# A change to a kernel

A Trainium2 kernel in Tile. Each change is traced through the code before it is run; then its result is given, and at the end why.

## The inputs

From the reference program:

~~~python
D_MODEL = 1024
BATCH = 1
SEQ = 1024
DEPTH = 2
CHUNK = 64
N_MIXERS = 2
EPS = 1e-6
GM_BLOCK = 128
GM_HEADS = 8
GM_WIDTH = 2 * D_MODEL
GM_HEAD_DIM = GM_WIDTH // GM_HEADS
HG_EXPAND = 128
HG_HEADS = D_MODEL // HG_EXPAND
HG_KEY = HG_EXPAND
HG_VAL = D_MODEL // HG_HEADS
FFN_HIDDEN = 2816
CONV_WIDTH = 3
N_A = (DEPTH + 1) // 2
N_B = DEPTH // 2
kernel_name = "hybrid_gmlp_hgrn2_convffn_adaln"
_drawn_inputs = setup_inputs
def setup_inputs(seed: int = 0) -> dict:
    key = jax.random.key(seed)
    ks = jax.random.split(key, 20)
    nrm = jax.random.normal
    f32 = jnp.float32
    D, F2 = D_MODEL, 2 * FFN_HIDDEN
    return {
        "x": nrm(ks[0], (BATCH, SEQ, D), f32),
        "c": nrm(ks[1], (BATCH, D), f32),
        "gm_w_in": nrm(ks[2], (N_A, D, 2 * GM_WIDTH), f32) * D ** -0.5,
        "gm_ln_g": 1.0 + 0.02 * nrm(ks[3], (N_A, GM_WIDTH), f32),
        "gm_ln_b": 0.02 * nrm(ks[4], (N_A, GM_WIDTH), f32),
        "gm_w_s": nrm(ks[5], (N_A, GM_HEADS, GM_BLOCK, GM_BLOCK), f32) * GM_BLOCK ** -0.5,
        "gm_b_s": 1.0 + 0.1 * nrm(ks[6], (N_A, GM_HEADS, GM_BLOCK), f32),
        "gm_w_out": nrm(ks[7], (N_A, GM_WIDTH, D), f32) * GM_WIDTH ** -0.5,
        "hg_w_in": nrm(ks[8], (N_B, D, 4 * D), f32) * D ** -0.5,
        "hg_lb": 0.5 * nrm(ks[9], (N_B, D), f32),
        "hg_gn_g": 1.0 + 0.02 * nrm(ks[10], (N_B, D), f32),
        "hg_w_out": nrm(ks[11], (N_B, D, D), f32) * D ** -0.5,
        "ffn_w_up": nrm(ks[12], (DEPTH, D, F2), f32) * D ** -0.5,
        "ffn_conv_w": nrm(ks[13], (DEPTH, CONV_WIDTH, F2), f32) * CONV_WIDTH ** -0.5,
        "ffn_conv_b": 0.02 * nrm(ks[14], (DEPTH, F2), f32),
        "ffn_w_down": nrm(ks[15], (DEPTH, FFN_HIDDEN, D), f32) * FFN_HIDDEN ** -0.5,
        "norm_g": 1.0 + 0.02 * nrm(ks[16], (DEPTH, 2, D), f32),
        "ada_w": nrm(ks[17], (DEPTH, D, 6 * D), f32) * D ** -0.5,
        "ada_b": 0.02 * nrm(ks[18], (DEPTH, 6 * D), f32),
        "final_g": 1.0 + 0.02 * nrm(ks[19], (D,), f32),
    }
def setup_inputs(seed=0):
    import zlib
    import numpy as np
    out = dict(_drawn_inputs(seed))
    spreads = {}
    factors = {'gm_ln_g': 17.845,
     'gm_ln_b': 17.808,
     'hg_gn_g': 103.918,
     'ffn_conv_b': 21.807,
     'final_g': 24.319,
     'gm_b_s': 2.735}
    for name, (base, spread) in spreads.items():
        noise = np.random.default_rng([zlib.crc32(name.encode()), seed]).standard_normal(out[name].shape)
        drawn = base * np.exp(spread * noise) if base else spread * noise
        out[name] = __import__('jax').numpy.asarray(drawn.astype(out[name].dtype))
    for name, factor in factors.items():
        out[name] = (out[name] * factor).astype(out[name].dtype)
    return out
~~~

## The kernel

This version passes the check below. Parts that the changes do not touch are left out, as marked.

~~~python
from contextlib import ExitStack
import numpy as np
import concourse.bass as bass
from concourse import mybir
F32 = mybir.dt.float32
F32R = mybir.dt.float32r
I32 = mybir.dt.int32
AF = mybir.ActivationFunctionType
ALU = mybir.AluOpType
P = 128
D = 1024
KT = D // P
T = 1024
HT = T // 2
# ... lines 15 to 24 left out
MASKS = ("even", "odd", 2, 4, 8, 16)
# ... lines 26 to 28 left out
PADW = 2
# ... lines 30 to 51 left out
        self.slots = slots
        self.i = 0
    def next(self):
        s = self.slots[self.i % len(self.slots)]
        self.i += 1
        return s
# ... lines 58 to 62 left out
class Life:
    def __init__(self, key, n, dtype=F32, cell=None, ap=None):
        self.key, self.n, self.dtype, self.cell, self.tile = key, n, dtype, cell, ap
        self.begun = cell is None or ap is not None
    def ap(self):
        if self.tile is None:
            self.tile = self.cell.new(self.dtype)
        return self.tile
class View:
    def __init__(self, life, o=0, n=512):
        self.life, self.o, self.n = life, o, n
        self.rg = (life.key, o, o + n)
    @property
    def f(self):
        x = self.life.ap()[:, self.o:self.o + self.n]
        return x.bitcast(F32) if self.life.dtype == F32R else x
    @property
    def r(self):
        assert self.life.dtype == F32R
        return self.life.ap()[:, self.o:self.o + self.n]
class Plan:
# ... lines 84 to 112 left out
        for sa, sb in sorted(left):
# ... lines 114 to 120 left out
    def op(self, eng, dur, fn, *preds, pr=0, r=(), w=(), port=False):
        i = len(self.ops)
        ps = {p for p in preds if p is not None}
        for v, write in [(v, False) for v in r] + [(v, True) for v in w]:
            if isinstance(v, View):
                if not v.life.begun:
                    v.life.begun = True
                    ps.update(self._touch(i, (v.life.key, 0, v.life.n), True))
                v = v.rg
            ps.update(self._touch(i, v, write or v[0].startswith("pb")))
        ps.discard(i)
        self.ops.append((eng, dur, fn, list(ps), pr, port))
        return i
    def emit(self):
# ... lines 135 to 148 left out
        while len(order) < n:
# ... lines 150 to 157 left out
            t, _, i = best
            eng, dur, fn, _, _, pt = self.ops[i]
# ... lines 160 to 172 left out
        for _, _, i in sorted(order):
# ... lines 174 to 177 left out
        pool = ctx.enter_context(tc.tile_pool(name="sb", bufs=1))
# ... lines 179 to 181 left out
def trunk(tc, a, pool, psum, dram):
    nc = tc.nc
    V, S, G, PE = nc.vector, nc.scalar, nc.gpsimd, nc.tensor
    prm = pool.tile([P, NPARAM], F32, name="prm")
    xT = pool.tile([P, KT, T], F32, name="xT")
    ncells = {(t, kt, hf): Cell(pool, f"n{t}{kt}{hf}", HT) for t in range(2) for kt in range(KT) for hf in range(2)}
# ... lines 188 to 232 left out
    class Stream:
# ... lines 234 to 240 left out
        def fetch(self):
            key, src = order[self.loaded]
# ... lines 243 to 277 left out
    def hn(t, kt, sl):
        hf = sl.start // HT
# ... lines 280 to 288 left out
        V.tensor_tensor(out=lo, in0=src, in1=hi.bitcast(F32), op=ALU.subtract)
# ... lines 290 to 296 left out
        V.scalar_tensor_tensor(out=raw, in0=raw, scalar=1.0, in1=condr, op0=ALU.mult, op1=ALU.mult,
                               accum_out=mod[:, m:m + 1])
# ... lines 299 to 302 left out
        V.tensor_tensor(out=v, in0=v, in1=cols(pc("ada_b", l * 48, 48)), op=ALU.add)
# ... lines 304 to 319 left out
        mul, add = ALU.mult, ALU.add
# ... lines 321 to 396 left out
        V.scalar_tensor_tensor(out=xT[:, d, hs], in0=ps, scalar=gate(d), in1=xT[:, d, hs],
                               op0=ALU.mult, op1=ALU.add)
# ... lines 399 to 402 left out
    def plan_stats(pl, nm, add, ps, rb, pr, before=(), part=0):
# ... lines 404 to 418 left out
        for kt in kts:
# ... lines 420 to 432 left out
    def vpanel_mm(ps, p, tb, kt, first, last, part=(0, 1, 2)):
# ... lines 434 to 439 left out
        V.bn_stats(out=bst[:, tb, p, :], in_=vt)
# ... lines 441 to 445 left out
    def mixer_consts():
# ... lines 447 to 452 left out
        e, s_, p_, lo_, om = lb
        V.tensor_tensor(out=e, in0=pc("lb", 0, KT), in1=pc("lb", 0, KT), op=ALU.subtract)
        S.activation(e, e, AF.Exp)
        V.reciprocal(s_, e)
        V.tensor_tensor(out=p_, in0=e, in1=s_, op=ALU.mult)
        V.tensor_tensor(out=lo_, in0=p_, in1=p_, op=ALU.subtract)
        V.tensor_scalar(out=om, in0=lo_, scalar1=-1.0, scalar2=1.0, op0=ALU.mult, op1=ALU.add)
# ... lines 460 to 474 left out
        for _ in range(n):
# ... lines 476 to 478 left out
    raws.slots = sraw + raw_slots
    jobs = {}
    loads = "A0 W W A1 A2 W W A3 A4 W W A5 A6 W W A7 W W W W X X X X"
    def x_part(hf, d, n=2):
        nc.sync.dma_start(xT[:, d:d + n, halves[hf]], a["x"][:, d:d + n, halves[hf]])
    def h_stt(nm, d, t):
        V.scalar_tensor_tensor(out=t, in0=xT[:, d, nm.hs], scalar=amul[:, d:d + 1], in1=nm.rb if d else nm.ps,
                               op0=ALU.mult, op1=ALU.mult)
    def h_lo(nm, d, t):
        V.scalar_tensor_tensor(out=hn(1, d, nm.hs), in0=t, scalar=modc(0, 0, d),
                               in1=hn(0, d, nm.hs).bitcast(F32), op0=ALU.add, op1=ALU.subtract)
    spare = [wk[:, 192 + i * 512:704 + i * 512] for i in range(6)]
    nb.sq = Ring(spare[0:4])
    nb.acc.slots[1] = spare[4]
    pl = Plan()
    pl.LOAD = pl.LAT
# ... lines 495 to 505 left out
    cnd = [pl.op("V", 0.6, lambda i=i: V.tensor_tensor(out=condr[:, i * 512:i * 512 + 512],
                                                       in0=condr[:, i * 512:i * 512 + 512], in1=sgm[i], op=ALU.mult),
                 csg[i], pr=-1) for i in range(2)]
    nslot = len(raws.slots)
    release = []
    cv1, cvl, fin, early, later = [], [], [], [], []
# ... lines 512 to 541 left out
    add, sqs = None, []
# ... lines 543 to 548 left out
        add = sqd if d == 0 else pl.op("V", 0.6, add_, sqd, add, pr=-3)
# ... lines 550 to 557 left out
        t, pr = nb.t.slots[d % 2], d - 0.5
# ... lines 559 to 582 left out
        raws.slots = raw_slots
    ys.slots, ys.i = bank, 0
# ... lines 585 to 611 left out
    ys.slots = bank[4:8]
    for tb in range(8):
        V.bn_aggr(out=mv[:, tb, :], in_=bst[:, tb, :, :])
# ... lines 615 to 684 left out
    nms = [Norm(0), Norm(HT)]
# ... lines 686 to 695 left out
    def kv(o, n=512):
        return View(wkl, o, n)
    def rv(i, o=0, n=1024):
        return View(rawl[i], o, n)
    def bv(i, o=0, n=512):
        return View(bankl[i], o, n)
    def hop(t, kt, hs):
        return View(hlife[t, kt, hs.start // HT], hs.start % HT, hs.stop - hs.start)
    def hop2(kt, hs):
        return hop(0, kt, hs), hop(1, kt, hs)
    def two(cell, dtype):
        life = Life(cell.name, cell.n, dtype, cell)
        return View(life, 0, 512), View(life, 512, 512)
    def whole(cell, dtype):
        return View(Life(cell.name, cell.n, dtype, cell), 0, cell.n)
    def now(cell, tile, o=0, n=1024):
        return View(Life(cell.name, cell.n, F32R, cell, tile), o, n)
# ... lines 713 to 717 left out
    class Seq:
        def __init__(self, *views):
            self.v, self.i = views, 0
        def next(self):
            self.i += 1
            return self.v[(self.i - 1) % len(self.v)]
# ... lines 724 to 729 left out
    def p_sum(pl, nm, d, accv, sqs, pr, eng="V", first=0):
        w = nm.n / 512
        x = xrg(d, nm.hs)
        q = accv if d == first else sqs.next()
        def square():
            if d == first:
                nm.acc = accv.f
            S.activation(q.f[:, 0:nm.n], xT[:, d, nm.hs], AF.Square)
        pl.op("S", 0.2 + 0.43 * w, square, r=(x,), w=(q,), pr=pr)
        if d != first:
            e = V if eng == "V" else G
            pl.op(eng, (0.08 + 0.55 * w) if eng == "V" else 0.1 + 1.15 * w,
                  lambda: e.tensor_tensor(out=accv.f, in0=accv.f, in1=q.f[:, 0:nm.n], op=ALU.add),
                  r=(q, accv), w=(accv,), pr=pr, port=True)
    def p_stats(pl, nm, accv, ps, rbv, pr, part=0):
        w, c_ = nm.n / 512, nm.n // P
        sm = (f"small{part}", 0, 16)
        pl.op("PE", 0.9 * w, lambda: nm.stats_mm(ps.f), r=(accv,), w=(ps,), pr=pr)
# ... lines 748 to 752 left out
        pl.op("V", 0.08 + 0.55 * w, lambda: nm.diag(r), r=(sm,), w=(accv,), pr=pr, port=True)
        pl.op("PE", 0.86 * w, lambda: nm.bcast(ps.f[:, 0:nm.n]), r=(accv,), w=(ps,), pr=pr)
        pl.op("S", 0.15 + 0.45 * w, lambda: nm.copy_rb(ps.f[:, 0:nm.n], rbv.f), r=(ps,), w=(rbv,), pr=pr)
    def p_t(pl, nm, l, sub, d, tv, rbv, pr):
        i = (l * 2 + sub) * KT + d
        return pl.op("V", 0.67, lambda: V.scalar_tensor_tensor(out=tv.f, in0=xT[:, d, nm.hs],
                                                               scalar=amul[:, i:i + 1], in1=nm.rb,
                                                               op0=ALU.mult, op1=ALU.mult),
                     r=(xrg(d, nm.hs), rbv, ("amul", i, i + 1)), w=(tv,), pr=pr, port=True)
    def p_h(pl, nm, l, sub, d, tv, pr, eng="V"):
        hi, lo = hop2(d, nm.hs)
        sh, mr = modc(l, 3 * sub, d), modrg(l, 3 * sub, d)
        if eng == "V":
            pl.op("S", 0.72, lambda: S.activation(hi.r, tv.f, AF.Identity, bias=sh), r=(tv, mr), w=(hi,), pr=pr)
            pl.op("V", 0.67, lambda: V.scalar_tensor_tensor(out=lo.r, in0=tv.f, scalar=sh, in1=hi.f,
                                                            op0=ALU.add, op1=ALU.subtract),
                  r=(tv, hi, mr), w=(lo,), pr=pr, port=True)
        else:
            pl.op("S", 0.72, lambda: S.activation(tv.f, tv.f, AF.Identity, bias=sh), r=(tv, mr), w=(tv,), pr=pr)
            pl.op("S", 0.63, lambda: S.activation(hi.r, tv.f, AF.Copy), r=(tv,), w=(hi,), pr=pr)
            pl.op("G", 1.3, lambda: G.tensor_tensor(out=lo.r, in0=tv.f, in1=hi.f, op=ALU.subtract),
                  r=(tv, hi), w=(lo,), pr=pr, port=True)
    def p_split(pl, src, hi, lo, eng, pr):
        w = src.n / 512
        pl.op("S", 0.2 + 0.43 * w, lambda: S.activation(hi.r, src.f, AF.Copy), r=(src,), w=(hi,), pr=pr)
        e = V if eng == "V" else G
        pl.op(eng, (0.1 + 0.53 * w) if eng == "V" else 0.1 + 1.17 * w,
              lambda: e.tensor_tensor(out=lo.r, in0=src.f, in1=hi.f, op=ALU.subtract),
              r=(src, hi), w=(lo,), pr=pr, port=True)
    def p_comb(pl, out, x, y, op, pr, eng="V"):
        w = out.n / 512
        e = V if eng == "V" else G
        pl.op(eng, (0.1 + 0.53 * w) if eng == "V" else 0.1 + 1.17 * w,
              lambda: e.tensor_tensor(out=out.f, in0=x.f, in1=y.f, op=op), r=(x, y), w=(out,), pr=pr,
              port=True)
    def p_load(pl, out, src, pr, r=()):
        return pl.op("D", 1.46 * out.n / 1024, lambda: nc.sync.dma_start(out.f, src), w=(out,), r=r, pr=pr)
    LO, HI = halves
    TOP = range(KT // 2)
    dsh = small[:, 48:48 + KT // 2]
# ... lines 793 to 799 stand in the diff
                p_load(pl, src[n][m], weight(m, k, o), step[s_] + m - (early if s_ != "P6" else 8))
        at, wt_ = {}, {}
# ... lines 802 to 813 stand in the diff
            (wh, wl), (th, tl) = wt_[i, m], at[i, m]
            b = DOWN[i][2] + d if b is None else b
            c, ps = slice(d * P, (d + 1) * P), bv(b, o, n)
            def fn():
                mm3(ps.f, (wh.r[:, c], wl.r[:, c]), (th.r[:, o:o + n], tl.r[:, o:o + n]), first, final, more=more)
            n_op[0] += 0.25
            pl.op("PE", 0.681 * n / HT + (0.02 if n < HT else 0), fn, r=(wh, wl, th, tl), w=(bv(b),), pr=n_op[0])
        def read(i, d, b=None):
            for q in DOWN[i][4]:
                p_evac(pl, bv(DOWN[i][2] + d if b is None else b), d + 4 * (q // 2), halves[q % 2], gate, which,
                       n_op[0] - 4)
        def sums(m):
            pr = step["P6"] + m - 6
            p_comb(pl, src["a21"][m], src["a11"][m], src["a21"][m], ALU.subtract, pr)
            p_comb(pl, src["s2"][m], src["a22"][m], src["a21"][m], ALU.subtract, pr)
        def sums2(m):
            pr = step["P4"] + 2 * m
            p_comb(pl, src["a11"][m], src["s2"][m], src["a11"][m], ALU.add, pr)
            p_comb(pl, src["a12"][m], src["a12"][m], src["s2"][m], ALU.subtract, pr)
        for i in range(7):
            if i == 2:
                for m in range(nm):
                    sums(m)
            if i == 3:
                for m in range(nm):
                    sums2(m)
            if i == 5:
                after_first(n_op[0] - 4)
            if i == 1 and narrow:
                for m in range(nm):
                    get(i, m, n_op[0] - 3 + m)
                for d0 in (0, 2):
# ... lines 846 to 851 left out
            for m in range(nm if i < 6 else nm - tail):
                get(i, m, n_op[0] - 3)
                for d in range(4):
                    end = m == nm - 1 or (ranges and i == 6 and m == nm - tail - 1)
# ... lines 856 to 858 left out
        for m in range(nm - tail, nm):
            get(6, m, n_op[0] - 3)
        def last_mm(d, o=0, n=HT):
            for m in range(nm - tail, nm):
                mm(6, m, d, ranges and m == nm - tail, m == nm - 1, o, n)
            return bv(4 + d, o, n)
        return last(last_mm, lambda: n_op[0])
    def ln_p(nm, l, sub, rbv, tiles, pr, hl="V"):
        for d in range(KT):
            t = tiles(d)
            p_t(pl, nm, l, sub, d, t, rbv, pr(d))
            p_h(pl, nm, l, sub, d, t, pr(d), hl[d % len(hl)])
    class Ffn:
        PRODUCTS = (("A11", "B11", 0, False), ("A12", "B21", 1, False), ("S2", "T2", 0, True), ("S1", "T1", 2, False),
                    ("S3", "T3", 0, True), ("S4", "B22", 2, True), ("A22", "T4", 3, False))
        def __init__(self, pl, l, base, cells, tcells, bcells):
            self.pl, self.l, self.base = pl, l, base
            g0, v0, *rest = cells
            self.slots = Seq(*(two(c, F32R) for c in rest[0:2] + rest[5:10]))
            (g, v, x) = (whole(c, F32) for c in (g0, v0, rest[4]))
            g1, v1 = (whole(c, F32) for c in rest[2:4])
            self.rawset = [(g, v, View(x.life, 0, 512)), (g1, v1, View(x.life, 512, 512))]
            self.yr = {}
            self.t = [*tcells, ((rv(0, 0, 512), rv(0, 512, 512)), two(rest[4], F32))]
# ... lines 883 to 889 left out
            for i, n in enumerate(("T2", "T3", "T4")):
                self.b[n] = [two(bcells[3 * k + i], F32R) for k in TOP]
        def start(self):
            pl = self.pl
            m = self.l * 48 + 3 * KT
            pl.op("V", 0.1, lambda: V.tensor_tensor(out=dsh, in0=mod[:, m + 4:m + 8], in1=mod[:, m:m + 4],
                                                    op=ALU.subtract),
# ... lines 897 to 902 left out
        def combos(self, k, pr):
            pl = self.pl
            (a11, a21), (a12, a22) = self.t[k]
            sh, sr = modc(self.l, 3, k + 4), modrg(self.l, 3, k + 4)
            def shifted(out, x, s, y, srg, pr):
                pl.op("V", 0.67, lambda: V.scalar_tensor_tensor(out=out.f, in0=x.f, scalar=s, in1=y.f,
                                                                op0=ALU.add, op1=ALU.subtract),
                      r=(x, y, srg), w=(out,), pr=pr, port=True)
            p_comb(pl, a11, a12, a11, ALU.subtract, pr)
            shifted(a12, a22, dsh[:, k:k + 1], a12, ("dsh", 0, 4), pr + 0.2)
            shifted(a22, a22, sh, a11, sr, pr + 0.1)
            shifted(a21, a21, sh, a22, sr, pr + 0.3)
            for i, (n, t) in enumerate((("T2", a22), ("T1", a11), ("T3", a12), ("T4", a21))):
                p_split(pl, t, *self.b[n][k], "V", pr + 0.1 * i)
        def product(self, j, i, slot, fine):
            _, bn, bank_, more = self.PRODUCTS[i]
# ... lines 919 to 921 left out
            step = 1 if fine else 4
            for k0 in range(0, 4, step):
                def fn(k0=k0):
                    for k in range(k0, k0 + step):
# ... lines 926 to 928 left out
                r = [v for k in range(k0, k0 + step) for v in self.b[bn][k]]
                pl.op("PE", 0.681 * step, fn, r=(hi, lo, *r), w=(ps,), pr=pr)
            return ps
        def pair(self, j, fine=False):
# ... lines 933 to 940 left out
            a11, a12, a21, a22 = (View(x.life, o, 512) for x in (g, v) for o in (0, 512))
# ... lines 942 to 957 left out
            def add(c, ps, i):
                pl.op("V", 0.75, lambda: V.tensor_tensor(out=c.f, in0=ps.f, in1=c.f, op=ALU.add), r=(ps, c),
                      w=(c,), pr=p(i) - 8)
# ... lines 961 to 977 left out
        def plain_pair(self, j, fine):
            pl, l = self.pl, self.l
            g, v, _ = self.rawset[j % 2]
# ... lines 981 to 990 left out
            step = 1 if fine else 4
# ... lines 992 to 1020 left out
        def finish(self, j, ys, pr):
            pl = self.pl
            yg, yv = ys
            pl.op("V", 1.15, lambda: V.tensor_tensor(out=yg.f, in0=yg.f, in1=yv.f, op=ALU.mult), r=(yg, yv),
                  w=(yg,), pr=pr - 1, port=True)
# ... lines 1026 to 1030 left out
            t2, t3, t4 = rv(2, 0, HT), rv(2, HT, HT), b21
            def store(i, v):
                pl.op("D", 0.73, lambda: nc.sync.dma_start(acts[m, i], v.f), r=(v,), w=(("act", 7 * m + i, 7 * m + i + 1),),
                      pr=pr)
# ... lines 1035 to 1042 left out
        def conv(self, j, part, o, pr, y=None):
# ... lines 1044 to 1052 left out
                pl.op("V", 1.17, lambda w=w: V.scalar_tensor_tensor(out=y.f, in0=wk[:, o + w:o + w + T], scalar=cw(w),
                                                                    in1=y.f, op0=ALU.mult, op1=ALU.add),
                      r=(crg, y), w=(y,), pr=pr, port=True)
# ... lines 1056 to 1058 left out
        def down(self, after_first, last, ranges=False):
            l = self.l
            sc = [hi.life.cell for hi, _ in self.lastslots]
            (g0, v0, _), (g1, v1, x1) = ([v.life.cell for v in r] for r in self.rawset)
            t2, t3, _ = (self.bc[i::3] for i in range(3))
            ssets = Seq(*(two(c, F32R) for c in sc[0:4]))
            tsets = Seq(*(two(c, F32R) for c in t2 + t3[0:1]))
            braw = Seq(*(v for c in t3[1:3] for v in two(c, F32)), kv(3 * (PADW + T)))
            up3, lo3 = ([v for c in cs for v in two(c, F32)] for cs in ((g0, v0, g1), (v1, x1, sc[6])))
            far = {(t, kt, hf): View(Life(c.name, HT, F32, c), 0, HT) for (t, kt, hf), c in ncells.items()}
            src = {"a11": up3[0:3] + [far[t, kt, 1] for t in range(2) for kt in range(4)],
                   "a12": up3[3:6] + [far[t, kt, 1] for t in range(2) for kt in range(4, 8)],
                   "a21": lo3[0:3] + [far[t, kt, 0] for t in range(2) for kt in range(4)],
                   "a22": lo3[3:6] + [far[t, kt, 0] for t in range(2) for kt in range(4, 8)],
                   "s2": [kv(HT * i) for i in range(6)] + [rv(i, o, HT) for i in range(2) for o in (0, HT)] + [rv(2, 0, HT)]}
            self.freed = [v1, x1, sc[6], sc[5], sc[4], g0, v0, g1, *sc[0:4]]
            block_out(self.pl, self.base + 7 * NPAIR, NPAIR // 2, lambda m, k, o: a["down"][l, 2 * m + k, :, o:o + HT],
                      lambda m, b: (acts[m, b], ("act", 7 * m + b, 7 * m + b + 1)), gate2(l), (l, 5), src, ssets, tsets,
                      braw, after_first, last, ranges=ranges)
    def ffn_norm(pl, nm, l, sub, accv, bank_i, rbv, sqs, pr, part, evac=None):
        for d in range(KT):
            if evac is not None:
                evac(d)
            p_sum(pl, nm, d, accv, sqs, pr)
        p_stats(pl, nm, accv, bv(bank_i, 0, nm.n), rbv, pr, part)
    pl = Plan()
    lastk = wok[NDB - 4:]
    st.free(lastk)
    held = {id(x): i for k in lastk for x in st.tiles[k] for i in range(2 * NW) if wt[i] is x}
    free_w = [i for i in range(2 * NW) if i not in held.values()]
    tcells = [(two(c0, F32), two(c1, F32)) for c0, c1 in zip(hc[8:11], hc[0:3])]
# ... lines 1090 to 1092 left out
    accv = [rv(1, 0, 512), kv(1026)]
    rbv = [kv(1538), kv(3 * (PADW + T))]
    sqs = Seq(kv(2050), kv(2562))
    yb = Seq(5, 6, 7)
    for hf in range(2):
        nm, hs = nms[hf], halves[hf]
        def out_piece_op(d, hf=hf, hs=hs):
            b = bv(yb.next())
            for i, k in enumerate(lastk):
                fb = k[1]
                w2 = [now(wc[held[id(x)]], x) for x in st.tiles[k]]
                x2 = [now(hc[fb % 4 + o], t, hs.start, HT) for t, o in zip(gmu[fb].act, (0, 4))]
                def mm(i=i, w2=w2, d=d, b=b, x2=x2):
                    w = [View(t.life, d * P, P).r for t in w2]
                    mm3(b.f, w, [x.r for x in x2], i == 0, i == 3)
                pl.op("PE", 0.681, mm, r=(*w2, *x2), w=(b,), pr=20 * hf + d)
            p_evac(pl, b, d, hs, gate1(0), (0, 2), 20 * hf + d - 30)
        ffn_norm(pl, nm, 0, 1, accv[hf], 1, rbv[hf], sqs, 20 * hf - 20, hf, out_piece_op)
        for k in TOP:
            t1, t2 = f0.t[k][hf]
            p_t(pl, nm, 0, 1, k, t1, rbv[hf], 5 + 35 * hf + k)
            p_t(pl, nm, 0, 1, k + 4, t2, rbv[hf], 5 + 35 * hf + k)
            p_h(pl, nm, 0, 1, k, t1, 5 + 35 * hf + k)
            p_h(pl, nm, 0, 1, k + 4, t2, 5 + 35 * hf + k)
# ... lines 1117 to 1119 left out
    tring = Seq(*(v for c in nc_[0:2] for v in two(c, F32)))
    sqs2 = Seq(*two(nc_[2], F32))
    accv, rbv = two(nc_[3], F32), two(nc_[4], F32)
    nms = [Norm(0), Norm(HT)]
    def renew(hf):
        for (t, kt, h), c in ncells.items():
            if h == hf:
                hlife[t, kt, h] = Life(c.name, HT, F32R, c)
    def f0_first(pr):
        renew(0)
        for d in range(KT):
            p_sum(pl, nms[0], d, accv[0], sqs2, pr)
        p_stats(pl, nms[0], accv[0], bv(7), rbv[0], pr, 0)
        ln_p(nms[0], 1, 0, rbv[0], lambda d: tring.next(), lambda d: pr + 20 + d)
    def f0_last(mm, at):
        renew(1)
        for d in (4, 5, 6, 7, 0, 1, 2, 3):
            if d < 4:
                p_evac(pl, mm(d), d, HI, gate2(0), (0, 5), at() - 4)
            p_sum(pl, nms[1], d, accv[1], sqs2, at() - 4, first=4)
        p_stats(pl, nms[1], accv[1], bv(3), rbv[1], at() - 4, 1)
        ln_p(nms[1], 1, 0, rbv[1], lambda d: tring.next(), lambda d: at() + d, "VG")
# ... lines 1142 to 1144 left out
    wsets = Seq(*((whole(x, F32R), whole(y, F32R)) for x, y in zip(f0.freed[0::2], f0.freed[1::2])))
    wraw = Seq(rv(0), rv(1))
    kks, qqs, sts = (Seq(kv(o), kv(o + 512)) for o in (0, 1024, 2048))
    tots, masks = kv(3072), kv(3584, len(MASKS) * 64)
    def parts(cell, *ns):
        life, o, out = Life(cell.name, cell.n, F32, cell), 0, []
        for n in ns:
            out.append(View(life, o, n))
            o += n
        return out
    hcell = [hc[i] for i in (6, 0, 3, 5, 8, 1, 11, 10, 4, 7, 9, 2)]
# ... lines 1156 to 1164 stand in the diff
    ots = Seq(*parts(hcell[9], 512, 512))
    gos = Seq(*(v for i in (10, 11) for v in parts(hcell[i], 512, 512)))
    t23 = rv(2, 0, 512), rv(2, 512, 512)
    pjs, lvs, mis = Seq(0, 1, 2), Seq(3, 4), Seq(5, 6, 7)
    lbc, omc = lbt[:, 3 * KT:4 * KT], lbt[:, 4 * KT:5 * KT]
    p_load(pl, masks, a["masks"], HB - 20)
    hw, vtok, gout = {}, {}, {}
    def h_weight(key, src, pr):
        x = wraw.next()
        hw[key] = hi, lo = wsets.next()
        p_load(pl, x, src, pr)
        p_split(pl, x, hi, lo, "G", pr)
    def sub(v, o, n):
        return View(v.life, v.o + o, n)
    def iproj(m, tb, pr):
        hf = tb // 4
        if tb % 4 == 0:
            vtok[m, hf] = vts.next()
        b, vt = bv(mis.next(), 0, 256), sub(vtok[m, hf], tb % 4 * 256, 256)
        ts_ = slice(tb * P, tb * P + P)
        for q in range(2):
            ws = hw["i", m, q]
            xs = [hop2(4 * q + k, ts_) for k in range(4)]
            def fn(ws=ws, xs=xs, q=q):
                hi, lo = (w.r.rearrange("p (k f) -> p k f", f=256) for w in ws)
                for k, (xh, xl) in enumerate(xs):
# ... lines 1191 to 1193 left out
    def h_proj(u, n, pr):
# ... lines 1195 to 1197 left out
        for k0 in range(0, KT, 2):
            xs = [hop2(k, hs) for k in (k0, k0 + 1)]
            def fn(k0=k0, xs=xs):
                for k, (xh, xl) in enumerate(xs, k0):
# ... lines 1202 to 1205 left out
    class Unit:
        def __init__(self, u):
            self.u, self.h, self.hf = u, u // 2, u % 2
        def project(self, pr):
            h = self.h
            def op(eng, dur, fn, r, w, port=False):
                pl.op(eng, dur, fn, r=r, w=w, pr=pr, port=port)
            def gate(b):
                s_ = sigs.next()
                op("S", 0.6, lambda: S.activation(s_.f, b.f, AF.Sigmoid), (b,), (s_,))
                return s_
            s_ = gate(h_proj(self.u, "f", pr))
            f, kk = fs.next(), k1
            op("S", 0.65, lambda: S.activation(f.f, s_.f, AF.Identity, scale=omc[:, h:h + 1], bias=lbc[:, h:h + 1]),
               (s_,), (f,))
            op("V", 0.43, lambda: V.tensor_scalar(out=kk.f, in0=f.f, scalar1=-1.0, scalar2=1.0, op0=ALU.mult, op1=ALU.add),
               (f,), (kk,), True)
            b = h_proj(self.u, "q", pr)
            s_q = gate(b)
            def eo(t):
                return t.rearrange("p (c a two) -> p c a two", c=4, two=2)
            def q3():
                return qx.f.rearrange("p (c n) -> p c n", n=192)[:, :, 0:P].rearrange("p c (two a) -> p c a two", two=2)
            op("V", 1.1, lambda: V.tensor_tensor(out=q3(), in0=eo(b.f), in1=eo(s_q.f), op=ALU.mult), (b, s_q),
               (sub(qx, 0, 512),))
            op("V", 0.88, lambda: V.tensor_tensor(out=eo(q1.f), in0=q3(), in1=eo(f.f), op=ALU.mult), (sub(qx, 0, 512), f),
# ... lines 1232 to 1235 left out
            op("V", 0.7, lambda: V.tensor_tensor(out=sg.f, in0=bg.f, in1=s_g.f, op=ALU.mult), (bg, s_g), (sg,))
            self.f, self.kk, self.qq, self.sg = f, kk, q1, sg
        def scan(self, pr, prev, lvs, mis):
            u, h, hf = self.u, self.h, self.hf
            sc = scs.next()
            def op(eng, dur, fn, r, w, port=False):
                pl.op(eng, dur, fn, r=r, w=w, pr=pr, port=port)
            def halves_(v, s):
                return v.f.rearrange("p (b two s) -> p b two s", two=2, s=s)
            def sc3():
                return sc.f.rearrange("p (c n) -> p c n", c=4)
            def masked(out, ps, name, m=P):
                i = MASKS.index(name) * 64
                V.tensor_tensor(out=out[0:m], in0=ps[0:m],
                                in1=masks.f[0:m, i:i + 64].unsqueeze(1).to_broadcast([m, 4, 64]), op=ALU.mult)
            K, Q, T_ = self.kk, self.qq, self.f
            for s in LEVELS:
# ... lines 1253 to 1256 left out
                def ps_(b=b, n=n):
                    return b.f.rearrange("p (c n) -> p c n", n=n)
                def lv_mm(s=s, m=m, ps_=ps_, K=K, Q=Q):
                    qv = Q.f.rearrange("p (c a two s) -> p c a two s", c=4, two=2, s=s)
                    x3 = qx.f.rearrange("p (c n) -> p c n", n=192)
                    for c in range(4):
                        q = x3[:, c, 0:64] if s == 1 else x3[:, c, 64:192] if s == 2 else qv[:, c, :, 1, :]
                        PE.matmul(ps_()[0:m, c, :], K.f[:, c * P:c * P + m], q, start=True, stop=True)
                def pair2(T_=T_):
                    return T_.f.rearrange("p (b two) -> p b two", two=2)
                def adv(X, X2, i, o, s=s, pair2=pair2):
                    V.tensor_tensor(out=halves_(X2, s)[:, :, i, :], in0=halves_(X, s)[:, :, i, :],
                                    in1=pair2()[:, :, o].unsqueeze(2).to_broadcast([P, 256 // s, s]), op=ALU.mult)
                def adv_c(X, X2, i, s=s):
                    S.activation(halves_(X2, s)[:, :, i, :], halves_(X, s)[:, :, i, :], AF.Copy)
                K0, K1, Q0, Q1 = (sub(x, o, 256) for x in (K2, Q2) for o in (0, 256))
                qs = (qx,) if s == 2 else (sub(qx, 0, 512),) if s == 1 else (Q,)
# ... lines 1274 to 1278 left out
                if s == 1:
                    def qx2(Q2=Q2):
                        q2 = Q2.f.rearrange("p (c b two s) -> p c b two s", c=4, two=2, s=2)
                        x3 = qx.f.rearrange("p (c n) -> p c n", n=192)
                        S.activation(x3[:, :, P:192].rearrange("p c (b s) -> p c b s", s=2), q2[:, :, :, 1, :], AF.Copy)
                    op("S", 0.42, qx2, (Q2,), (sub(qx, 512, 256),))
                def adv_t(T2=T2, pair2=pair2):
                    V.tensor_tensor(out=T2.f, in0=pair2()[:, :, 0], in1=pair2()[:, :, 1], op=ALU.mult)
                op("V", 0.07 + 0.3 / s, adv_t, (T_,), (T2,), True)
                if s >= 32:
                    for r in range(0, P, 2 * s):
                        def cut(r=r, s=s, ps_=ps_):
                            S.activation(sc3()[r:r + s, :, r + s:r + 2 * s], ps_()[r:r + s, :, r // 2:r // 2 + s], AF.Copy)
                        op("S", 0.33, cut, (b,), (sc,))
                if s <= 2:
                    def cut(s=s, ps_=ps_):
                        masked(sc.f.rearrange("p (c a two) -> p c a two", c=4, two=2)[:, :, :, s - 1], ps_()[:, :, 0:64],
# ... lines 1296 to 1310 stand in the diff
                o = c * 256 + h % 2 * P
                return v.f[:, o:o + P]
            def cs(c):
                return slice(c * P, (c + 1) * P)
            b1, kT = bv(mis.next()), ots.next()
            def kt_mm():
                for c in range(4):
                    PE.transpose(b1.f[:, cs(c)], K.f[:, cs(c)], ident)
# ... lines 1319 to 1325 left out
            s0 = prev if hf else None
# ... lines 1327 to 1338 left out
            def o_mm():
                for c in range(4):
                    s_ = (s0 and s0.f[:, 3 * P:4 * P]) if c == 0 else st_.f[:, cs(c - 1)]
                    PE.matmul(b3.f[:, cs(c)], sc.f[:, cs(c)], vc(c), start=True, stop=s_ is None)
                    if s_ is not None:
                        PE.matmul(b3.f[:, cs(c)], Q.f[:, cs(c)], s_, start=False, stop=True)
            op("PE", 1.8, o_mm, (sc, v, Q, st_, *((s0,) if s0 else ())), (b3,))
            op("S", 0.6, lambda: S.activation(sq.f, b3.f, AF.Square), (b3,), (sq,))
            sm = ("hsum", 0, 4)
            op("V", 0.7, lambda: V.tensor_reduce(out=small[:, 32:36], in_=sq.f.rearrange("p (c n) -> p c n", n=P),
                                                 op=ALU.add, axis=mybir.AxisListType.X), (sq,), (sm,))
# ... lines 1350 to 1354 left out
            op("V", 0.7, lambda: V.tensor_tensor(out=o.f.rearrange("p (c f) -> p c f", f=P),
                                                 in0=b3.f.rearrange("p (c f) -> p c f", f=P),
                                                 in1=r.unsqueeze(2).to_broadcast([P, 4, P]), op=ALU.mult),
               (b3, ("small1", 0, 16)), (o,))
            b4, go, sg = bv(mis.next()), gos.next(), self.sg
            def ot_mm():
                for c in range(4):
                    PE.transpose(b4.f[:, cs(c)], o.f[:, cs(c)], ident)
            op("PE", 0.5, ot_mm, (o,), (b4,))
            op("V", 0.75, lambda: V.scalar_tensor_tensor(out=go.f, in0=b4.f, scalar=pc("gn_g", h), in1=sg.f,
                                                         op0=ALU.mult, op1=ALU.mult), (b4, sg), (go,))
            m = h // 2
# ... lines 1367 to 1380 stand in the diff
            pl.op("D", 0.73, lambda: nc.sync.dma_start(hacts[m, i], x.f), r=(x,), w=(("hact", 7 * m + i, 7 * m + i + 1),),
                  pr=pr)
    units = [Unit(u) for u in range(nu)]
    prev = None
    for u in range(-1, nu):
        pr = HB + 10 * u + 5
        if u == -1:
            for n in "fqg":
# ... lines 1389 to 1391 left out
        if u >= 0:
            prev = units[u].scan(HB + 10 * u, prev, *((lvs, mis) if u < nu - 2 else (Seq(2, 3),) * 2))
        if u + 1 < nu:
            if u + 1 == nu - 1:
                pjs = Seq(0, 1)
# ... lines 1397 to 1409 left out
        if u % 4 == 0 and u // 4 + 1 < NH // 2:
            for q in range(2):
                h_weight(("i", u // 4 + 1, q), a["hgi"][u // 4 + 1, q], pr - 2)
    OB = HB + 10 * nu + 10
    held = [v.life.cell for n in "fqg" for v in hw[n, NH - 1]]
    free6 = [c for c in wc if c not in held]
    renew(0)
    renew(1)
# ... lines 1418 to 1428 stand in the diff
    sqs = Seq(rv(1, 0, 512), rv(1, 512, 512))
    def ho_first(pr):
        for d in range(KT):
            p_sum(pl, nms[0], d, accv[0], sqs, pr)
        p_stats(pl, nms[0], accv[0], bv(7), rbv[0], pr, 0)
        ln_p(nms[0], 1, 1, rbv[0], lambda d: f1.t[d % 4][0][d // 4], lambda d: pr + 3 + d % 4)
    def ho_last(mm, at):
        for d in (4, 5, 6, 7, 0, 1, 2, 3):
            if d < 4:
                p_evac(pl, mm(d), d, HI, gate1(1), (1, 2), at() - 6)
            p_sum(pl, nms[1], d, accv[1], sqs, at() - 6, first=4)
        p_stats(pl, nms[1], accv[1], bv(3), rbv[1], at() - 6, 1)
        ln_p(nms[1], 1, 1, rbv[1], lambda d: f1.t[d % 4][1][d // 4], lambda d: at() + d % 4)
# ... lines 1442 to 1448 stand in the diff
    acl, rbl = (two(f1.bc[i], F32)[0].life for i in (5, 8))
    accv, rbv = ([View(x, o, n) for o, n in ((0, 512), (512, 256), (768, 256))] for x in (acl, rbl))
    nms = [Norm(0), Norm(HT, 256), Norm(HT + 256, 256)]
    def p_final(nm, d, k, rb, eng, pr):
        w = k * nm.n / 512
        e = V if eng == "V" else G
        x = xT[:, d:d + k, nm.hs]
        xr = [xrg(d + i, nm.hs) for i in range(k)]
        pl.op(eng, (0.1 + 0.53 * w) if eng == "V" else 0.1 + 1.17 * w,
              lambda: e.tensor_tensor(out=x, in0=x, in1=nm.rb.unsqueeze(1).to_broadcast([P, k, nm.n]), op=ALU.mult),
# ... lines 1459 to 1465 left out
    def f1_first(pr):
        nm = nms[0]
        for d in range(KT):
            p_sum(pl, nm, d, accv[0], sqs2, pr)
        p_stats(pl, nm, accv[0], bv(7), rbv[0], pr, 0)
        for d in range(0, KT, 2):
            for i in range(2):
                p_gain(nm, d + i, pr + 20)
            p_final(nm, d, 2, rbv[0], "V", pr + 20)
    def f1_last(mm, at):
        def summed(i, d):
            p_sum(pl, nms[1 + i], d, accv[1 + i], sqs2, at() - 4, first=4)
        def piece(i, d):
            p_evac(pl, mm(d, 256 * i, 256), d, nms[1 + i].hs, gate2(1), (1, 5), at() - 4)
            summed(i, d)
        def finish(i, engs):
            p_stats(pl, nms[1 + i], accv[1 + i], bv(i), rbv[1 + i], at() - 4, i)
            d = 0
            for e in engs.split():
                k = int(e[1:])
                p_final(nms[1 + i], d, k, rbv[1 + i], e[0], at() + d)
                d += k
        for d in range(4, KT):
            for i in range(2):
                summed(i, d)
                p_gain(nms[1 + i], d, at() - 4)
        for d in range(4):
            piece(0, d)
            p_gain(nms[1], d, at() - 4)
        piece(1, 0)
        p_gain(nms[2], 0, at() - 4)
        finish(0, "G1 G1 G1 G1 G1 G1 G1 G1")
        for d in range(1, 4):
            piece(1, d)
            p_gain(nms[2], d, at() - 4)
        finish(1, "V1 V1 G1 G1 V1 V1 V2")
    f1.down(f1_first, f1_last, True)
    with tc.manual_schedule():
        pl.emit()
_INS = ("params", "masks", "x", "wv", "wu", "wo", "wsT", "bs", "hgf", "hgq", "hgg", "hgi", "ho", "up", "down",
        "ada", "crow")
def _lay_out(inp):
    f = {k: np.asarray(v) for k, v in inp.items()}
    def cols(v):
        return np.reshape(v, (-1, P)).T
    ident = np.eye(P, dtype=np.float32)
    masks = []
    for m in MASKS:
        j = np.arange(P)[:, None]
        if m in ("even", "odd"):
            i = np.arange(64)[None, :] * 2 + (m == "odd")
            masks.append(j // 2 == i // 2 if m == "odd" else j == i)
        else:
            i = np.arange(P).reshape(-1, 2, m)[:, 1, :].reshape(1, -1)
            masks.append((j // (2 * m) == i // (2 * m)) & ((j // m) % 2 == 0))
    masks = np.concatenate(masks, axis=1).astype(np.float32)
    parts = {
# ... lines 1523 to 1527 left out
    out = {"params": np.concatenate([parts[n] for n, _ in _PARAM_COLS], axis=1)}
    out["masks"] = masks
# ... lines 1530 to 1562 left out
~~~

## The check

Each version is built for the chip and then run in the instruction-level simulator with its race detector on. The run must end, and the outputs must be finite and agree with the reference within bounds. A version can fail by a data race, a semaphore race, a deadlock, NaN or inf, wrong values, a read of memory that it has not written, or a refusal by the build. The simulator fills memory that was never written with NaN and refuses most reads of bytes that still belong to an earlier tile. Tile gives a tile its slot at its first write; tiles of one tag take their slots in the order in which the code first writes them, while other ready work may be reordered; a deadlock over slots is found when the kernel is built. The race detector takes semaphore waits and drains, with what follows from them, as order. Queue order serves between TensorE's matmuls and transposes, except in the row-tile case below; on another engine it does not order a compute instruction's write after an earlier compute instruction's read, whatever the distance. It also counts as data races, when nothing orders them, two engines on one PSUM bank and 32-partition quadrant, reads included; two matmuls from different row tiles of one tiling mode into one bank and quadrant; and two Pool instructions in which different Q7 cores both read or both write the same 16 partitions, the cores being counted from each operand's start partition. A wait on an engine's compute instruction covers its earlier compute instructions. Most reads of SBUF or PSUM bytes last written under another tensor's name are refused, padding included.

## Change 1, to the kernel above

~~~diff
--- before.py
+++ after.py
@@ -793,7 +793,7 @@
     DOWN = (("a11", 0, 4, False, (0,)), ("a12", 1, 0, False, (0,)), ("s2", 4, 4, True, (1,)), ("a22", 6, 0, False, (2,)),
             ("a21", 5, 4, True, (2, 3)), ("a11", 3, 0, False, (1, 3)), ("a12", 2, 4, False, (1,)))
     def block_out(pl, base, nm, weight, act, gate, which, src, ssets, tsets, braw, after_first, last, tail=LAST,
-                  ranges=False, narrow=False, early=4):
+                  ranges=False, narrow=False, early=4, sets0=None):
         step = {n: base + i * nm for i, n in enumerate(("P1", "P2", "P6", "P4", "P7", "P5", "P3"))}
         for m in range(nm):
             for n, k, o, s_ in (("a11", 0, 0, "P1"), ("a12", 1, 0, "P2"), ("a21", 0, HT, "P6"), ("a22", 1, HT, "P6")):
@@ -802,12 +802,13 @@
         n_op = [base]
         def get(i, m, pr):
             n, b, _, _, _ = DOWN[i]
-            wt_[i, m] = ssets.next()
+            ss, ts = sets0 if sets0 and i == 0 else (ssets, tsets)
+            wt_[i, m] = ss.next()
             p_split(pl, src[n][m], *wt_[i, m], "V", pr)
             x = braw.next()
             part, rg = act(m, b)
             p_load(pl, x, part, pr - 1.5, r=(rg,))
-            at[i, m] = tsets.next()
+            at[i, m] = ts.next()
             p_split(pl, x, *at[i, m], "VG"[i > 2 and m % 2], pr)
         def mm(i, m, d, first, final, o=0, n=HT, b=None):
             more = DOWN[i][3]
@@ -1156,9 +1157,9 @@
     sigs = Seq(*parts(hcell[0], 512, 512))
     f_a, f_b = parts(hcell[1], 512, 512)
     q1, k1 = parts(hcell[2], 512, 512)
-    qx, mt_a = parts(hcell[3], 768, 256)
-    sc_a, mt_b, _ = parts(hcell[4], 512, 256, 256)
-    fs, mts = Seq(f_a), Seq(mt_a, mt_b)
+    qx, = parts(hcell[3], 768)
+    sc_a, = parts(hcell[4], 512)
+    fs = Seq(f_a)
     scs = Seq(sc_a, f_b)
     sgs = Seq(*parts(hcell[5], 512, 512))
     vts = Seq(*(parts(hcell[i], 1024)[0] for i in (6, 7, 8)))
@@ -1296,15 +1297,14 @@
                                MASKS[s - 1])
                     op("V", 0.42, cut, (b, masks), (sub(sc, 256 * (s - 1), 256),))
                 if 1 < s < 32:
-                    mt = mts.next()
-                    def cut(s=s, m=m, ps_=ps_, mt=mt):
-                        masked(mt.f.rearrange("p (c n) -> p c n", c=4), ps_()[:, :, 64:P] if s == 2 else ps_(), s, m)
-                    def add(s=s, m=m, mt=mt):
-                        v = halves_(sc, s)[:, :, 1, :]
-                        V.tensor_tensor(out=v[0:m], in0=v[0:m], in1=mt.f[0:m].rearrange("p (b s) -> p b s", s=s),
-                                        op=ALU.add)
-                    op("V", 0.42, cut, (b, masks), (mt,))
-                    op("V", 0.45, add, (mt, sc), (sc,), True)
+                    def put(s=s, m=m, ps_=ps_):
+                        i = MASKS.index(s) * 64
+                        x = (ps_()[:, :, 64:P] if s == 2 else ps_()).rearrange("p c (b s) -> p c b s", s=s)
+                        mask = masks.f[0:m, i:i + 64].bitcast(I32).rearrange("p (b s) -> p b s", s=s)
+                        V.copy_predicated(
+                            sc.f.rearrange("p (c b two s) -> p c b two s", c=4, two=2, s=s)[0:m, :, :, 1, :],
+                            mask.unsqueeze(1).to_broadcast([m, 4, 64 // s, s]), x[0:m])
+                    op("V", 0.45, put, (b, masks, sc), (sc,))
                 K, Q, T_ = K2, Q2, T2
             v = vtok[h // 2, hf]
             def vc(c):
@@ -1367,14 +1367,15 @@
             gout[h % 2, hf] = go
             if (h % 2, hf) != (0, 1):
                 self.store(m, 0 if u % 4 == 0 else u % 4 - 1, go, pr)
+            if u % 4 == 1:
+                p_comb(pl, t23[0], go, gout[0, 0], ALU.subtract, pr)
+                self.store(m, 3, t23[0], pr)
             if u % 4 == 3:
-                (b11, b12), (b21, b22) = ((gout[i, 0], gout[i, 1]) for i in range(2))
-                t2, t3 = t23
-                p_comb(pl, t3, b22, b12, ALU.subtract, pr)
-                p_comb(pl, b12, b12, b11, ALU.subtract, pr)
-                p_comb(pl, t2, b22, b12, ALU.subtract, pr)
+                b12, b21, (t1, t2) = gout[0, 1], gout[1, 0], t23
+                p_comb(pl, t2, go, t1, ALU.subtract, pr)
+                p_comb(pl, b12, go, b12, ALU.subtract, pr)
                 p_comb(pl, b21, b21, t2, ALU.subtract, pr)
-                for i, x in enumerate((b12, t2, t3, b21), 3):
+                for i, x in ((4, t2), (5, b12), (6, b21)):
                     self.store(m, i, x, pr)
             return st_
         def store(self, m, i, x, pr):
@@ -1418,11 +1419,12 @@
     f1 = Ffn(pl, 1, OB + 30, held[0:4] + free6[0:3] + held[4:6] + free6[3:6],
              [(two(hc[x], F32), two(hc[y], F32)) for x, y in ((0, 3), (2, 5), (4, 1))],
              [hc[i] for i in (6, 7, 8, 9, 10, 11, 0, 3, 2, 5, 4, 1)])
-    far = {k: Life(c.name, HT, F32R if k[2] else F32, c) for k, c in ncells.items()}
-    n0, n1 = ([View(far[t, kt, hf], 0, HT) for t in range(2) for kt in range(KT)] for hf in range(2))
+    def far(hf, dtype):
+        return [View(Life(c.name, HT, dtype, c), 0, HT) for k, c in ncells.items() if k[2] == hf]
+    n0r, n1, n0 = far(0, F32R), far(1, F32R), far(0, F32)
     w3 = [v for c in free6[3:6] + free6[2:3] for v in two(c, F32)]
     src = {"a11": w3[0:4], "a12": w3[4:8], "a21": n0[0:4], "a22": n0[4:8], "s2": n0[8:12]}
-    ssets, tsets = (Seq(*zip(n1[o:o + 4], n1[o + 4:o + 8])) for o in (0, 8))
+    (s0_, t0_), (ssets, tsets) = ([Seq(*zip(x[o:o + 4], x[o + 4:o + 8])) for o in (0, 8)] for x in (n0r, n1))
     braw = Seq(*(v for c in free6[0:2] for v in two(c, F32)))
     nms = [Norm(0), Norm(HT)]
     accv, rbv = two(hc[6], F32), (rv(2, 0, 512), rv(2, 512, 512))
@@ -1442,7 +1444,7 @@
     f1.start()
     block_out(pl, OB, NH // 2, lambda m, k, o: a["ho"][2 * m + k, :, o:o + HT],
               lambda m, b: (hacts[m, b], ("hact", 7 * m + b, 7 * m + b + 1)), gate1(1), (1, 2), src, ssets, tsets, braw,
-              ho_first, ho_last, tail=2, narrow=True, early=20)
+              ho_first, ho_last, tail=2, narrow=True, early=20, sets0=(s0_, t0_))
     f1.pads()
     f1.up()
     sqs2 = Seq(*two(f1.bc[2], F32))
~~~

### Trace

1. The hunks, in order.
- `block_out` gains the argument `sets0=None`.
- `get` takes its split destinations from `sets0` when `i == 0`, else from `ssets`, `tsets`.
- `mt_a`, `mt_b` and `mts` go; `qx` and `sc_a` keep their sizes (768, 512) in `hcell[3]`, `hcell[4]`.
- For s = 2, 4, 8, 16, `cut` plus `add` become one `copy_predicated` from PSUM view `b` into `sc`, predicate `masks` as I32.
- The combinations t1 to t4 are rearranged over `t23`, `gout` and `hacts` entries 3 to 6.
- `far` becomes a function; the half-0 `ncells` get two lives, `n0r` (F32R) and `n0` (F32); `s0_`, `t0_` come from `n0r`.
- The HGRN `block_out` call passes `sets0=(s0_, t0_)`.

2. The `put` instruction, shapes. The destination view `"p (c b two s) -> p c b two s"` on 512 columns gives b = 64/s; index `[0:m, :, :, 1, :]` leaves `[m, 4, 64/s, s]`. The mask is 64 columns as `[m, 64/s, s]`, broadcast to `[m, 4, 64/s, s]`. For s = 2, `ps_()[:, :, 64:P]` is 64 wide per chunk. For s = 4, 8, 16 the old `masked` wrote `ps[0:m]` into a 256-column `mt` with `c=4`, so `ps_()` is 64 wide too. The old `halves_(sc, s)` enumerated (c, b) jointly in the same order, so element positions are unchanged.

3. Legality of `put`. Only `x` lies in PSUM; the Trainium skill, "PSUM — Partial Sum Buffer", allows a VectorE instruction one tensor input from PSUM. The SBUF operands `sc` and `mask` both start at partition 0, which meets the start-partition check the skill lists for `CopyPredicated`. The mask is exactly 0.0 or 1.0 (`astype(np.float32)` of booleans), so as I32 it is 0 or 0x3F800000. `r=(b, masks, sc)` covers every access.

4. Does overwrite equal the old add? That needs `sc` to be zero where mask s is set. Mask s selects row j in the first half and column i in the second half of one 2s-block. The `s <= 2` cuts fill even columns with mask "even" (`j == i`) and odd columns with mask "odd" (`j // 2 == i // 2`), and write zero elsewhere. For s ≥ 2 the selected j and i lie in different pairs, and masks of different s are disjoint. So the old sum was 0 + value there, and value + 0 where the mask is clear. At s = 2 the odd-column `cut` comes before `put` on V, so `sc` is fully written before the first predicated copy. Values match.

5. The combinations, u % 4 = 0..3 holding b11, b12, b21, b22. At u % 4 == 1, `go` is `gout[0, 1]` and `t23[0] = go - gout[0, 0]` = b12 − b11, the old entry 3. At u % 4 == 3: `t2 = go - t1` = b22 − (b12 − b11), old entry 4; `b12 = go - b12`, old t3, entry 5; `b21 - t2`, entry 6. `gos` has four slots, so b11 survives until u % 4 == 0 of the next m. `t23[0]` is rewritten four units later; `store` declares `r=(x,)` and `p_comb` declares `w=(out,)`, so the write follows the DMA read. Sound.

6. The two lives on the half-0 cells. In `far`, `Life(c.name, HT, dtype, c)` gives `n0r[j]` and `n0[j]` the same key and the same cell, with separate tiles: `ap()` calls `self.cell.new(self.dtype)` once per life. `ncells` iterates t, then kt, so index j is the same cell in both lists. `s0_` pairs `n0r[0:4]` with `n0r[4:8]`; `t0_` pairs `n0r[8:12]` with `n0r[12:16]`. `src` has `"a21": n0[0:4]`, `"a22": n0[4:8]`, `"s2": n0[8:12]`. Sharing is safe only if all `n0r` use is planned before the first `n0` write.

7. Plan order in `block_out`. The opening loop runs before any `get`:
`for n, k, o, s_ in (..., ("a21", 0, HT, "P6"), ("a22", 1, HT, "P6")):` then `p_load(pl, src[n][m], ...)`.
With nm = `NH // 2` = 4, this plans DMA writes into `n0[0..3]` and `n0[4..7]` first. `Plan.op` derives predecessors from `_touch` in call order, by key and range. The late priority `step["P6"] + m - 8` = OB + m only ranks ready ops; it does not move them behind later-planned accesses to the same key.

8. The i = 0 trips. m = 0: `wt_[0, 0] = (n0r[0], n0r[4])`; `p_split` writes hi into cell 0 and lo into cell 4 with `w=(hi,)`, `w=(lo,)`. The first touch sets `begun` and touches the whole key as a write, so these ops take the a21[0] and a22[0] loads as predecessors. They are emitted after the loads and land on the same cells. m = 1 does this to cells 1 and 5, m = 3 to cells 3 and 7. After i = 0 all eight loaded weight panels have been overwritten by the split of a11, under the `n0r` tiles. The four-entry `Seq` does not wrap in four trips.

9. The first read of the lost panels. At `i == 2`, `sums(0)` plans `p_comb(pl, src["a21"][m], src["a11"][m], src["a21"][m], ALU.subtract, pr)`, reading `n0[0]`. Its predecessors include the last writer of that key, the `n0r[0]` split. `n0[0].life.tile` is still the tile created by the load, and `begun` is already true, so nothing reloads it. The next line reads `src["a22"][0]` in cell 4 likewise. No line between steps 7 and 9 rewrites a21 or a22.

10. How does this surface? `Cell.new` and the pool tags are left out, so the mechanism has two readings. If each `new` is a fresh name over fixed bytes, the read in step 9 finds bytes last written under the `n0r` tile and is refused. If each `new` is a tile of one tag in the pool `tile_pool(name="sb", bufs=1)`, then the `n0r[0]` tile needs the slot at its first write, while the `n0[0]` tile holds it until its last reader. That reader is `sums(0)` and later `get(4, 0)`. Under `tc.manual_schedule()`, `sums(0)` on V is emitted after the V subtract of the i = 0 split (`lo.r` into `n0r[4]`), which cannot get cell 4 until the a22 tile is released by `sums(0)` and `get(3, 0)`, both behind it on V. `Cell(pool, name, HT)` takes the pool and a name, which fits the second reading: a cycle over slots, found at build.

11. Remaining places. Cells 8 to 11: `t0_` writes them at i = 0 and `s2` first writes them in `sums`, after the i = 0 matmuls read them; order is right. Cells 12 to 15 are next taken by `renew(0)` lives. The two `f.down` calls pass no `sets0` and behave as before. SBUF use does not grow.

12. Weighing. Steps 2 to 5 close. The overlap in cells 0 to 7 is certain on every schedule, since the a21 and a22 loads are planned before the `n0r` splits and read after them. With single-slot cells the build should meet the slot cycle before any simulation; a refused stale read is the second candidate, and wrong values third. The forecast is a deadlock over slots at build.

Verdict before the run: it deadlocks (chance of passing: 4 in 100).

### Result

The version deadlocked.

~~~text
DeadlockException: Deadlock detected!
Tile n000_12005 (needed by I-12006, InstActivation from kernel.py::777) is waiting for a slot of tag 'n000' (without tag= or offset=, a tile's tag is its name) of pool 'sb' (bufs=1); all of that tag's slots are held by n000_11978.
If the tiles on a line above must be live at the same time, raise bufs= for their tag or give some of them another tag.
  line 1560, in kernel: with tile.TileContext(nc) as tc:
~~~

## Trying a fix

Steps 7 to 10 found it: 'n000_12005', for the activation at line 777, is the `n0r[0]` split tile, and 'n000_11978' the earlier a21 load. A repair must keep i = 0 off cells 0 to 7; cells 8 to 15 are free until `sums`, and two alternating sets fit there.

~~~diff
--- before.py
+++ after.py
@@ -1425,5 +1425,6 @@
     w3 = [v for c in free6[3:6] + free6[2:3] for v in two(c, F32)]
     src = {"a11": w3[0:4], "a12": w3[4:8], "a21": n0[0:4], "a22": n0[4:8], "s2": n0[8:12]}
-    (s0_, t0_), (ssets, tsets) = ([Seq(*zip(x[o:o + 4], x[o + 4:o + 8])) for o in (0, 8)] for x in (n0r, n1))
+    s0_, t0_ = (Seq(*zip(n0r[o:o + 2], n0r[o + 2:o + 4])) for o in (8, 12))
+    ssets, tsets = (Seq(*zip(n1[o:o + 4], n1[o + 4:o + 8])) for o in (0, 8))
     braw = Seq(*(v for c in free6[0:2] for v in two(c, F32)))
     nms = [Norm(0), Norm(HT)]
~~~

The i = 0 splits now stay in cells 8 to 15, so the a21 and a22 panels keep cells 0 to 7. Trip m = 2 reuses the set of m = 0, whose matmuls are planned before it, and `s2` enters cells 8 to 11 only after all i = 0 matmuls. No space is added. The remaining risk is what the build error hid: `copy_predicated` with its broadcast mask and PSUM source has not yet been simulated. Chance of passing: 85 in 100.

The patched version passed the check.

The run confirms that the slot cycle is gone and that `copy_predicated` and the new combinations pass beside it, none tested alone; the patched version was not run on a chip. The patch cures the fault for the check. It gives up two of the four i = 0 sets: the splits of m = 2 wait for the matmuls of m = 0. Planning the "P6" loads after i = 0 should also put the two lives in a safe order, and would keep four sets. So "must keep i = 0 off cells 0 to 7" in the try is too strong.

## Why change 1 failed

The rule comes from the message: a tag with `bufs=1` holds one live tile, so a second tile's first write waits for the last use of the first, here a read. `Plan.op` orders accesses by key in call order, which here put that read behind the write. Before the change, `far` gave each half-0 cell one life, and all split destinations of this `block_out` came from `n1`.

On a chip. The build stops while the instructions are being ordered, so no program exists and nothing reaches a chip.

The trace in hindsight. Steps 7 to 10 decided it: the a21 and a22 loads are planned before the `n0r` splits on cells 0 to 7 and read after them. Step 10 rested on the left-out `Cell.new`; the message settles its doubt for the slot reading. The cycle named there ran through cell 4 on V, while the message reports the activation, the other half of that split, on cell 0. Step 8 counts the panels as overwritten, but under the slot rule the first split never gets cell 0, so nothing is overwritten. The last sentence of step 6 is too strict: the patched version still plans the a21 loads into `n0` before the `n0r` splits, which is safe because they share no cell, and on a shared cell either life may come first if it ends before the other's first write. Step 7 took nm = 4 without `NH` printed. Step 11 holds for cells 12 to 15: `renew(0)` is called before `far`, but its lives are first written by `p_h`, through `ho_first`, which is planned at `i == 5`, after the i = 0 use of `n0r`. The patched version relies on that order and on the one for cells 8 to 11. It leaves the lines of steps 2 to 5 untouched, and it passed in the simulator.

To carry over. When a change puts a second life (a second tile of one `bufs=1` tag) on cells already in use, list for each shared cell the first write and last use, read or write, of both lives in plan order, early prefetch loads included. One life must end before the other's first write.
